# A change to a kernel

A Trainium2 kernel in Tile. Each change is traced through the code before it is run; then its result is given, and at the end why.

## The inputs

From the reference program:

~~~python
D_MODEL = 1024
BATCH = 1
SEQ = 256
DEPTH = 1
D_CONV = D_MODEL // 2
D_POOL = D_MODEL // 2
D_SC = D_MODEL // 2
CONV_A_K = 31
SC_K = 3
POOL_WINDOWS = (2, 4, 8, 16)
N_POOL_GROUPS = len(POOL_WINDOWS)
POOL_GROUP_DIM = D_POOL // N_POOL_GROUPS
POOL_OUT_DIM = D_MODEL // N_POOL_GROUPS
MAX_WINDOW = max(POOL_WINDOWS)
N_BRANCH = 3
PROJ_SPLITS = (D_CONV, 2 * D_CONV, 2 * D_CONV + D_POOL, 2 * D_CONV + D_POOL + D_SC,
               2 * D_CONV + D_POOL + 2 * D_SC, 2 * D_CONV + D_POOL + 3 * D_SC)
D_IN_PROJ = 2 * D_CONV + D_POOL + 3 * D_SC + N_BRANCH * D_MODEL
N_MEM = 256
XATTN_HEADS = 4
XATTN_HEAD_DIM = D_MODEL // XATTN_HEADS
MOE_GROUPS = 4
EXPERTS_PER_GROUP = 4
N_EXPERTS = MOE_GROUPS * EXPERTS_PER_GROUP
EXPERT_TOP_K = 2
D_EXPERT = D_MODEL // 4
EPS = 1e-6
DEPTH_2 = 2
N_MIXERS = 2
N_NSA_LAYERS = (DEPTH_2 + 1) // 2
N_DIFF_LAYERS = DEPTH_2 // 2
HEAD_DIM = 64
ROPE_DIM = HEAD_DIM // 4
ROPE_THETA = 500000.0
NSA_HEADS = D_MODEL // HEAD_DIM
def setup_inputs(seed=0):
    out = dict(first_inputs(seed))
    for name, value in second_inputs(seed + 1).items():
        if name != "x":
            out[name + "_2"] = value
    return out
def setup_inputs(seed=0):
    import zlib
    import numpy as np
    out = dict(_drawn_inputs(seed))
    spreads = {}
    factors = {'ln_a_g': 2.955,
     'ln_a_b': 2.871,
     'pool_scale': 4.573,
     'norm_x_g': 8.0,
     'norm_mem_g': 4.842,
     'b_rg': 8.0,
     'b_re': 8.0,
     'norm_f_g': 3.289,
     'ln_mix_g_2': 8.0,
     'ln_mlp_g_2': 2.886,
     'b_ada_2': 2.696,
     'nsa_b_gate_2': 8.0,
     'nsa_q_gain_2': 8.0,
     'nsa_k_gain_2': 8.0,
     'nsa_pe_k_2': 8.0,
     'nsa_pe_v_2': 3.385,
     'diff_q_gain_2': 8.0,
     'diff_k_gain_2': 8.0,
     'diff_lk1_2': 3.752,
     'diff_lq2_2': 8.0,
     'diff_lk2_2': 8.0,
     'diff_subln_g_2': 172.739}
    for name, (base, spread) in spreads.items():
        noise = np.random.default_rng([zlib.crc32(name.encode()), seed]).standard_normal(out[name].shape)
        drawn = base * np.exp(spread * noise) if base else spread * noise
        out[name] = __import__('jax').numpy.asarray(drawn.astype(out[name].dtype))
    for name, factor in factors.items():
        out[name] = (out[name] * factor).astype(out[name].dtype)
    return out
~~~

## The kernel

This version passes the check below. Parts that the changes do not touch are left out, as marked.

~~~python
import math
from contextlib import ExitStack
import numpy as np
import concourse.bass as bass
import concourse.tile as tile
from concourse import mybir
from concourse._compat import with_exitstack
from concourse.masks import make_identity
F32 = mybir.dt.float32
F32R = mybir.dt.float32r
BF = mybir.dt.bfloat16
I32 = mybir.dt.int32
AF = mybir.ActivationFunctionType
OP = mybir.AluOpType
AX = mybir.AxisListType
P = 128
S = 256
D = 1024
# ... lines 19 to 33 stand in the diff
    nc = tc.nc
    V, SC, G, T = nc.vector, nc.scalar, nc.gpsimd, nc.tensor
    cp = ctx.enter_context(tc.tile_pool(name="consts", bufs=1))
    wr = ctx.enter_context(tc.tile_pool(name="wraw", bufs=6))
    wh = ctx.enter_context(tc.tile_pool(name="whl", bufs=6))
    act = ctx.enter_context(tc.tile_pool(name="act", bufs=2))
    sm = ctx.enter_context(tc.tile_pool(name="small", bufs=4))
    dp = ctx.enter_context(tc.tile_pool(name="dram", bufs=1, space=bass.MemoryType.DRAM))
    pa = ctx.enter_context(tc.tile_pool(name="psum_ada", bufs=1, space=bass.MemoryType.PSUM, reuse_waits="tile"))
    psum = {}
    KIND = {"fm": "mm", "tm": "mm", "s0": "mm", "s1": "mm", "gu": "mm", "logits": "mm", "cmp": "mm",
            "ada": "ada", "ss": "ss", "o": "acc", "mo": "acc", "py": "acc"}
    def phase(**n):
        end_phase()
        psum["st"] = ExitStack()
        psum["pool"] = psum["st"].enter_context(tc.tile_pool(name="psum", bufs=1, space=bass.MemoryType.PSUM, reuse_waits="tile"))
# ... lines 50 to 54 left out
    def bank(name="ax"):
        tag = KIND.get(name, "ax")
        if tag == "ada":
            return pa.tile([P, 512], F32, name=name)
        if tag not in psum["n"]:
            tag = "acc" if tag == "ss" else "mm"
        return psum["pool"].tile([P, 512], F32, tag=tag, name=name, bufs=psum["n"][tag])
    def bcast_row(ap1d, n):
        return bass.AP(tensor=ap1d.tensor, offset=ap1d.offset, ap=[[0, P], [1, n]])
    fence = {}
    last = {}
    def behind(e, ins):
        if e in fence:
            tc.add_manual_dep(ins.ins, fence[e].ins.name, NOSYNC, reason="behind the norm")
        return ins
    def wfetch(parts, raw=None):
        raw = wr.tile([P, CH], F32, tag="raw", name="raw") if raw is None else raw
        for view, src in parts:
            last["w"] = nc.sync.dma_start(view(raw), src)
        return raw
    def wsplit(raw, n):
        hi = wh.tile([P, CH], F32R, tag="whi", name="whi")
        lo = wh.tile([P, CH], F32R, tag="wlo", name="wlo")
        behind("A", SC.activation(hi[:, :n], raw[:, :n], AF.Copy))
        last["lo"] = behind("V", V.tensor_tensor(lo[:, :n], raw[:, :n], hi[:, :n].bitcast(F32), op=OP.subtract))
        return hi, lo
    def wload(parts, n):
        return wsplit(wfetch(parts), n)
    class wmat:
# ... lines 84 to 96 left out
        def load(self, n=None):
            w2d, K, c0, cols = self.src
            while len(self.res) < K and n != 0:
                if not self.raws:
                    self.fetch(1)
                hl = wsplit(self.raws.pop(0), self.nk * cols)
# ... lines 103 to 108 left out
    def mm_fm(ps, w, x, xk, c, first, last, ncol=P, **kw):
# ... lines 110 to 113 left out
    def mm_tm(ps, xT, xk, t0, w, first, last):
        xh, xl = xT
        T.matmul(ps, xh[:, xk, t0:t0 + P], w[0], start=first, stop=False)
        T.matmul(ps, xh[:, xk, t0:t0 + P], w[1], start=False, stop=False)
        return T.matmul(ps, xl[:, xk, t0:t0 + P], w[0], start=False, stop=last)
    def fm_block(w2d, K, c0, x, w=None, first=False):
        w = w.load() if w else wmat(w2d, K, c0, 256)
        ps = bank("fm")
# ... lines 122 to 132 left out
    def tm_steps(w2d, c0, xT, emit, cols=512, w=None):
        w = w.load() if w else wmat(w2d, KD, c0, cols)
        for t in range(2):
            ps = bank("tm")
            for k in range(KD):
                fence["T"] = mm_tm(ps[:, :cols], xT, k, t * P, w[k], k == 0, k == KD - 1)
            tick()
            later(emit(t, ps))
            yield
    def tm_block(*a, **kw):
# ... lines 143 to 149 stand in the diff
        if next(gen, pending) is not pending:
            pending.append(gen)
# ... lines 152 to 159 left out
        live, gens, r = [], list(gens), 0
# ... lines 161 to 169 left out
                "V": V.tensor_tensor(lo, src, hi.bitcast(F32), op=OP.subtract)}
# ... lines 171 to 179 left out
    def newton(ss, y, h, t, scale, add=EPS, p=P):
        ln(t, ss, bias=epsc[:p, {EPS: 0, EPS * EPS: 1}[add]], scale=scale)
        V.tensor_scalar(h, ss, -0.5 * scale, -0.5 * add, op0=OP.mult, op1=OP.add)
        SC.activation(y, t, AF.Exp, scale=-0.5)
        V.tensor_tensor(t, y, y, op=OP.mult)
        V.tensor_tensor(t, t, h, op=OP.mult)
        V.scalar_tensor_tensor(y, t, 1.5, y, op0=OP.add, op1=OP.mult)
# ... lines 187 to 205 left out
    def rstd(ss, add=EPS):
# ... lines 207 to 209 left out
    class norm:
        def __init__(self, gA, gB=None, at=0):
            self.gA, self.gB = gA, gB
            self.ss = bank("ss")
            self.hT = act_pair("hT", at)
        def squares(self, c):
            xs = xT[:, 2 * c:2 * c + 2, :]
            sq = act.tile([P, 2, S], F32, tag="qs", name="qs", bufs=1) if c == 0 else nt("sq")
            if c < 3:
                SC.activation(sq, xs, AF.Square)
            else:
                for f in range(2):
                    SC.activation(sq[:, f, :], xs[:, f, :], AF.Square)
            yield
            if c == 0:
                self.qs = sq
            elif c < 3:
                V.tensor_tensor(self.qs, self.qs, sq, op=OP.add)
            if c >= 2:
                for f in range(2):
                    fence["T"] = T.matmul(self.ss[:, :S], ones, (sq if c == 3 else self.qs)[:, f, :],
                                          start=c == 2 and f == 0, stop=c == 3 and f == 1)
        def finish(self, add=EPS):
            for e in "AV":
                fence.pop(e, None)
            r = rstd(self.ss[:, :S], add)
            hi, lo = self.hT
            for k0, n in ((0, 1), (1, 1), (2, 2), (4, 2), (6, 2)):
                ks = slice(k0, k0 + n)
                h = nt("h")[:, :n, :]
                V.tensor_tensor(h, xT[:, ks, :], bc(r.unsqueeze(1), [n, S]), op=OP.mult)
                for f in range(n):
                    k = k0 + f
                    if self.gB is not None and k % 4 == 3:
                        V.tensor_scalar(h[:, f, :], h[:, f, :], self.gA[:, k:k + 1], self.gB[:, k:k + 1],
                                        op0=OP.mult, op1=OP.add)
                    elif self.gB is None:
                        SC.activation(h[:, f, :], h[:, f, :], AF.Copy, scale=self.gA[:, k:k + 1])
                    else:
                        SC.activation(h[:, f, :], h[:, f, :], AF.Identity, scale=self.gA[:, k:k + 1],
                                      bias=self.gB[:, k:k + 1])
                fence.update(hilo(hi[:, ks, :], lo[:, ks, :], h))
            return self.hT
    def resid(c, ps, gate=None, nx=None):
# ... lines 254 to 263 left out
    def to_fm(h, aT, t, g):
        hi, lo = aT
# ... lines 266 to 275 left out
    def out_first(aT, w, k1, k0=0, ps=None):
        ps = ps or bank("fm")
# ... lines 278 to 282 left out
    def out_proj(aT, w2d, nx, gate=None, ws=(), ps0=None, res=None):
# ... lines 284 to 300 left out
    def bc(a, shape):
        return a.to_broadcast([P] + shape)
# ... lines 303 to 305 left out
    G.iota(jp, pattern=[[1, P]], base=0, channel_multiplier=-1, allow_small_or_imprecise_dtypes=True)
# ... lines 307 to 310 left out
    cond = cp.tile([P, KD], F32, name="cond")
# ... lines 312 to 317 left out
        ps = bank()
# ... lines 319 to 325 left out
    ada_todo = [(i, s, kk) for i, s in ((0, SH1), (0, SC1), (0, G1), (0, SH2), (0, SC2), (0, G2), (1, SH1), (1, SC1),
                                        (1, SH2), (1, G1), (1, SC2), (1, G2)) for kk in range(KD)]
    ada_bank = pa.tile([P, 2, S], F32, name="ada")
    ada_ready = []
    ada_part = {}
    ada_done = []
    def ada_load(n, pool):
        for _ in range(n):
            if not ada_todo:
                return
            i, s, kk = ada_todo.pop(0)
            raw = pool.tile([P, D], F32, tag="ada", name="ada")
            behind("D", nc.sync.dma_start(raw, A["w_ada_2"][i, kk * P:(kk + 1) * P, s * D:(s + 1) * D]))
            ada_ready.append((i, s, kk, raw))
# ... lines 340 to 343 left out
    def ada_mm(n=1, pool=None):
        for _ in range(n):
            if not ada_ready:
                return
            i, s, kk, raw = ada_ready.pop(0)
            if kk == 0:
                ada_part.update(ps=ada_bank[:, len(ada_done) % 2, :], new=True, acc=None)
            if pool is not None:
                new = ada_part["acc"] is None
                if new:
                    ada_part["acc"] = pool.tile([P, D], F32, tag="adv", name="adv", bufs=1)
# ... lines 355 to 363 stand in the diff
                ada_part["new"] = False
            if kk == KD - 1:
                if ada_part["acc"] is not None:
                    ada_rows(ones[:, :32], ada_part["acc"], ada_part["new"], True)
                later(ada_end(i, s, ada_part["ps"]))
                ada_done.append((i, s))
# ... lines 370 to 382 left out
    def ada_step(n, pool, v=False):
        for _ in range(n):
            if not ada_ready:
                ada_load(1, pool)
            ada_mm(1, pool if v else None)
    def adaln(i, j, g):
        assert {(i, 3 * j + SH1), (i, 3 * j + SC1)} <= set(ada_read)
        m = modc[:, i, 24 * j:24 * j + 24]
        gA = cp.tile([P, KD], F32, name="gA")
        V.scalar_tensor_tensor(gA, m[:, 8:16], 1.0, g, op0=OP.add, op1=OP.mult)
        return gA, m[:, 0:8]
# ... lines 394 to 396 left out
    with tc.tile_pool(name="kv", bufs=1, reuse_waits="tile") as kvp:
# ... lines 398 to 411 left out
        with tc.tile_pool(name="mix", bufs=1, reuse_waits="tile") as mx:
# ... lines 413 to 434 left out
            for c in range(4):
                ps = turned(hs, "hT", c)
                for f in range(2):
                    k = 2 * c + f
                    fence["A"] = SC.activation(hT[0][:, k, :], ps[:, f, :], AF.Copy, scale=c0_[:, k:k + 1])
                    fence["V"] = V.scalar_tensor_tensor(hT[1][:, k, :], ps[:, f, :], c0_[:, k:k + 1],
                                                        hT[0][:, k, :].bitcast(F32), op0=OP.mult, op1=OP.subtract)
            for c in range(4):
                V.tensor_copy(xT[:, 2 * c:2 * c + 2, :], turned(xr, "fm", c))
            w1 = wmat(win, KD, 512, 256)
# ... lines 445 to 451 stand in the diff
                norm_rows(m, m)
                to_fm(m, aM, t, g_mem)
# ... lines 454 to 464 left out
            kk = cp.tile([P, 2, 8], F32, name="kk")
# ... lines 466 to 482 left out
            rows = mx.tile([37, 512], F32, tag="sg", name="rows", bufs=4)
# ... lines 484 to 518 left out
                sg = mx.tile([P, 2, S], F32, tag="sg", name="sg", bufs=4)
# ... lines 520 to 531 left out
                sg = mx.tile([P, 2, S], F32, tag="sg", name="cx", bufs=4)
# ... lines 533 to 535 left out
                cv = mx.tile([P, 2, S], F32, tag="sg", name="cv", bufs=4)
# ... lines 537 to 564 left out
            aT = []
            def conv_norm():
                onesc = mx.tile([P, P], F32, tag="sg", name="onesc", bufs=4)
# ... lines 568 to 579 left out
                lt = mx.tile([P, 2, S], F32, tag="sg", name="lt", bufs=4)
# ... lines 581 to 589 left out
                aT.extend(mx.tile([P, 4, S], F32R, tag="acT" + c, name="aL" + c) for c in "hl")
                hilo(*aT, acv)
            mf = mx.tile([P, KD, S], F32, name="mf")
            for o in range(4):
                g1 = proj(16 + o)
                s1 = mx.tile([P, 2, S], F32, tag="sg", name="s1", bufs=4)
# ... lines 596 to 606 left out
                s2 = mx.tile([P, 2, S], F32, tag="sg", name="s2", bufs=4)
                SC.activation(s2, g2, AF.Sigmoid)
                ps = fm_block(A["w_c_out"][0], 4, 256 * o, cT)
                V.tensor_tensor(s2, ps, s2, op=OP.mult)
                V.tensor_tensor(mo, mo, s2, op=OP.add)
# ... lines 612 to 618 stand in the diff
                SC.activation(s0, proj(12 + o), AF.Sigmoid)
                s0s.append(s0)
            drain()
            for o in range(4):
                if o >= 2:
                    s0 = mx.tile([P, 2, S], F32, tag="sg", name="s0", bufs=4)
                    SC.activation(s0, proj(12 + o), AF.Sigmoid)
                    s0s.append(s0)
                s0 = s0s[o]
                ps = fm_block(A["w_a_out"][0], 4, 256 * o, aT)
                mo = mf[:, 2 * o:2 * o + 2, :]
                V.tensor_tensor(s0, ps, s0, op=OP.mult)
                V.tensor_tensor(mo, mo, s0, op=OP.add)
                hilo(mT[0][:, 2 * o:2 * o + 2, :], mT[1][:, 2 * o:2 * o + 2, :], mo)
# ... lines 633 to 639 stand in the diff
            wq = wmat(A["w_xq"][0], KD, 0, 256)
            drain()
# ... lines 642 to 648 stand in the diff
                qT = xp.tile([P, 2, S], F32, name="qT")
                SC.activation(qT, ps, AF.Copy)
# ... lines 651 to 656 left out
                mxs = sm.tile([P, 2], F32, tag="xm", name="xm")
# ... lines 658 to 660 left out
                E = xp.tile([P, 2, S], F32, name="E")
# ... lines 662 to 682 left out
                hilo(oT[0][:, 2 * h:2 * h + 2, :], oT[1][:, 2 * h:2 * h + 2, :],
                     ps.rearrange("p (f q) -> p f q", f=2))
            grow = xp.tile([P, D], F32, name="grow", bufs=1)
# ... lines 686 to 693 stand in the diff
            with nc.allow_non_contiguous_dma(reason="router weights"):
                nc.sync.dma_start(wrt[:, :, 0:4], A["w_rg"][0].rearrange("(k p) c -> p k c", p=P))
                nc.sync.dma_start(wrt[:, :, 4:20], A["w_re"][0].rearrange("(k p) c -> p k c", p=P))
            V.tensor_tensor(wrt, wrt, bc(g_ffn.unsqueeze(2), [KD, 32]), op=OP.mult)
# ... lines 698 to 700 left out
            xM = act.tile([P, 2, D], F32, tag="aTh", name="xM")
            lgb, ssb = bank("logits"), bank("ss")
            rq = {}
            def resid_r(c, ps, gate, nx):
# ... lines 705 to 725 left out
                elif c < 3:
                    V.tensor_tensor(rq["qs"], rq["qs"], sq, op=OP.add)
                if c >= 2:
                    for f in range(2):
                        fence["T"] = T.matmul(ssb[32:64, :S], ones[:, :32], (sq if c == 3 else rq["qs"])[:, f, :],
                                              start=c == 2 and f == 0, stop=c == 3 and f == 1)
                V.tensor_tensor(xM[:, :, 256 * c:256 * c + 256], pz.rearrange("p (t d) -> p t d", t=2),
# ... lines 733 to 738 stand in the diff
            SC.activation(lf[0:32, :], lgb[:32, :S], AF.Copy)
            V.tensor_copy(lf[32:64, :], ssb[32:64, :S])
            pl = bank()
            for t in range(2):
                fence["T"] = T.transpose(pl[:, 64 * t:64 * t + 64], lf[:, t * P:(t + 1) * P], ident[:64, :64])
            pl = pl[:, :128].rearrange("p (t c) -> p t c", t=2)
            rM = inv_rms(pl[:, :, 32], 2, 1.0 / D, "rM", cp)
# ... lines 746 to 752 stand in the diff
        nc.sync.dma_start(r, bcast_row(ap1d, n))
# ... lines 754 to 758 left out
        V.reduce_sum(ss, sq, axis=AX.X)
        return inv_rms(ss, n, 1.0 / dim, tag)
    def head_norm(pool, dst, src, n, gain, tag):
        V.tensor_tensor(dst, src, gain, op=OP.mult)
        r = head_rstd(pool, src, n, 64, tag)
        V.tensor_tensor(dst, dst, bc(r.unsqueeze(2), [n, 64]), op=OP.mult)
    def rope(pool, dst, src, t, n):
        cb = bc(cos[:, t, :].unsqueeze(1), [n, 8])
        sb = bc(sin[:, t, :].unsqueeze(1), [n, 8])
        x1, x2 = src[:, :, 0:8], src[:, :, 8:16]
        u = [pool.tile([P, n, 8], F32, tag=f"ro{n}{j}", name="ro") for j in range(4)]
        V.tensor_tensor(u[0], x1, cb, op=OP.mult)
        V.tensor_tensor(u[1], x2, sb, op=OP.mult)
        V.tensor_tensor(u[2], x2, cb, op=OP.mult)
# ... lines 773 to 779 stand in the diff
        b128 = mp.tile([P, 4], F32, name="b128")
        for j in range(4):
            V.memset(w4[:, j:j + 1], float(4 - j))
            V.memset(b128[:, j:j + 1], float(128 * j))
        tri = mp.tile([P, P], F32, name="tri")
        G.affine_select(out=tri, in_=ones, pattern=[[1, P]], compare_op=OP.is_gt, fill=0.0, base=0,
                        channel_multiplier=-1)
        slot_i = mp.tile([P, 512], F32, name="slot_i")
        G.iota(slot_i, pattern=[[1, 512]], base=0, channel_multiplier=0, allow_small_or_imprecise_dtypes=True)
        def st(shape, name):
            return mp.tile([P] + shape, F32, name=name)
        lg = L[:, :, 0:4]
        def first_max(l, nm):
            m = st([2], nm + "m")
            V.reduce_max(m, l, axis=AX.X)
            oh = st([2, 4], nm + "o")
            V.tensor_tensor(oh, l, bc(m.unsqueeze(2), [2, 4]), op=OP.is_equal)
# ... lines 797 to 803 stand in the diff
        T.matmul(pr[:, 0:4], tri, goh[:, 0, :], start=True, stop=True)
        T.matmul(pr[:, 4:8], ones, goh[:, 0, :], start=True, stop=False)
# ... lines 806 to 818 stand in the diff
        V.reduce_sum(rnk, rk, axis=AX.X)
        V.tensor_tensor(rk, goh, bc(b128.unsqueeze(1), [2, 4]), op=OP.mult)
        slot = st([2], "slot")
        V.reduce_sum(slot, rk, axis=AX.X)
        V.tensor_tensor(slot, slot, rnk, op=OP.add)
        okm = st([2], "okm")
        V.tensor_scalar(okm, rnk, 128.0, None, op0=OP.is_lt)
        cmax = st([1], "cmax")
        V.reduce_max(cmax, pr[:, 8:12], axis=AX.X)
        over = mp.tile([P, 1], I32, name="over")
        V.tensor_scalar(over, cmax, 128.0, None, op0=OP.is_gt)
        ada_load(N_R, ad)
        def gating():
            dg = st([2, 4], "dg")
            V.tensor_tensor(dg, lg, bc(gm_.unsqueeze(2), [2, 4]), op=OP.subtract)
            SC.activation(dg, dg, AF.Exp)
            gs = st([2], "gs")
            V.reduce_sum(gs, dg, axis=AX.X)
            gv = st([2], "gv")
            V.reciprocal(gv, gs)
            le = st([2, 4, 4], "le")
            for t in range(2):
                V.tensor_tensor(le[:, t], L[:, t, 4:20].rearrange("p (g j) -> p g j", g=4),
                                bc(goh[:, t, :].unsqueeze(2), [4, 4]), op=OP.mult)
            ls = st([2, 4], "ls")
            for t in range(2):
                V.reduce_sum(ls[:, t, :], le[:, t].rearrange("p g j -> p j g"), axis=AX.X)
            m1, o1 = first_max(ls, "e1")
            V.scalar_tensor_tensor(ls, o1, -3.0e38, ls, op0=OP.mult, op1=OP.add)
            m2, o2 = first_max(ls, "e2")
            V.tensor_tensor(m2, m2, m1, op=OP.subtract)
            SC.activation(m2, m2, AF.Exp)
            dn = st([2], "dn")
            V.tensor_scalar(dn, m2, 1.0, None, op0=OP.add)
            V.reciprocal(dn, dn)
            V.tensor_tensor(dn, dn, gv, op=OP.mult)
# ... lines 855 to 889 stand in the diff
            for gi in range(4):
                for t in range(2):
                    T.matmul(ps[:, gi * 4:gi * 4 + 4], Pf[:, t, gi * P:(gi + 1) * P], o1[:, t, :],
                             start=t == 0, stop=t == 1)
            gsl = mp.tile([P, 16], F32, tag="gsl", name="gsl")
            V.tensor_copy(gsl, ps[:, :16])
            PT = mp.tile([P, 4, S], F32R, tag="PT", name="PT")
            for q in range(2):
                ps = bank()
                for j in range(2):
                    for t in range(2):
# ... lines 901 to 921 stand in the diff
                    log_exp()
                V.scalar_tensor_tensor(sg, ps[:, 0:256], gsl[:, E:E + 1], sg, op0=OP.mult, op1=OP.mult)
                V.tensor_tensor(sg, ps[:, 256:512], sg, op=OP.mult)
                yield
# ... lines 926 to 947 stand in the diff
                y = (mp.tile([P, D], F32R, tag="yh", name="yh"), mp.tile([P, D], F32R, tag="yl", name="yl"))
                for n in range(2):
# ... lines 950 to 955 stand in the diff
                        d = 2 * c + f
                        for hl in range(2):
                            T.matmul(po[:, f * S:(f + 1) * S], y[hl][:, d * P:(d + 1) * P], PT[:, gi, :],
                                     start=hl == 0, stop=hl == 1)
                    xs = xT[:, 2 * c:2 * c + 2, :]
                    V.tensor_tensor(xs, po.rearrange("p (f q) -> p f q", f=2), xs, op=OP.add)
                    if nx is not None and gi == 3:
                        if c == 0:
                            sqs.append(mp.tile([P, 4, 2, S], F32, tag="sq", name="sq"))
                            sqs.append(split)
                        sq = sqs[0][:, c]
                        SC.activation(sq, xs, AF.Square)
                        for f in range(2):
                            k = 2 * c + f
                            fence["T"] = T.matmul(nx.ss[:, :S], gfe[:, k:k + 1].to_broadcast([P, P]), sq[:, f, :], start=k == 0,
# ... lines 971 to 977 stand in the diff
                tc.add_manual_dep(ld.ins, Pm_ins.ins.name, NOSYNC, reason="behind the places")
        with tc.If(flag > 0, preferred_fallthrough_block=False):
            sl2 = st([2], "sl2")
# ... lines 981 to 988 stand in the diff
        gA, gB = adaln(0, 0, g_mix0)
        gfA = cp.tile([P, KD], F32, name="gfA")
# ... lines 991 to 997 stand in the diff
        fence["D"] = last["w"]
        ada_load(N_N, ad)
        hT = nx.finish(EPS * EPS)
        ss = bank("ss1")
        for k in range(KD):
            behind("T", T.matmul(ss[:, :S], ones, sqs[0][:, k // 2, k % 2, :], start=k == 0, stop=k == KD - 1))
        ada_mm(N_N)
# ... lines 1005 to 1014 left out
    def cmp_weights(w1, half):
        raw = ad.tile([P, CH], F32, tag="ada", name="rawc")
        r3 = raw.rearrange("p (k c) -> p k c", k=8)
        nc.sync.dma_start(r3, A[w1][0, half * 1024:half * 1024 + 1024, :].rearrange("(k p) c -> p k c", p=P))
        return r3
    w = A["nsa_w_in_2"][0]
    with ExitStack() as st2:
        ad = st2.enter_context(tc.tile_pool(name="ad4", bufs=B_N, reuse_waits="tile"))
        npl = st2.enter_context(tc.tile_pool(name="nsa", bufs=1, reuse_waits="tile"))
        nw = st2.enter_context(tc.tile_pool(name="nsw", bufs=2, reuse_waits="tile"))
        cl = st2.enter_context(tc.tile_pool(name="cmp", bufs=1, reuse_waits="tile"))
        if True:
# ... lines 1027 to 1031 left out
            behind("V", V.tensor_scalar(nbg, nbg, -1.0, None, op0=OP.mult))
# ... lines 1033 to 1092 left out
            if True:
                Z = act.tile([P, 2, 1056], F32, tag="aTh", name="Z")
                Zg = Z[:, :, 0:1024].rearrange("p k (g q) -> p k g q", g=4)
                def emit_c(t, ps):
# ... lines 1097 to 1104 left out
                    for kv in range(2):
# ... lines 1106 to 1112 left out
                        else:
                            SC.activation(Zg[64:128, kv, :, 127:255], z3[64:128], AF.Copy)
                def compress():
                    hid = cl.tile([P, 2, 4, 16], F32, name="hid")
                    behind("V", V.memset(hid, 0.0))
# ... lines 1118 to 1120 left out
                    nc.sync.dma_start(w2[:, 0, :], A["nsa_w_ck2_2"][0])
                    nc.sync.dma_start(w2[:, 1, :], A["nsa_w_cv2_2"][0])
# ... lines 1123 to 1129 stand in the diff
                                                     start=kt == 0, stop=kt == 15))
                        V.tensor_copy(pecol[:, kv:kv + 1], pc[:, 64:65])
# ... lines 1132 to 1144 left out
                    kc = cl.tile([64, 64], F32, name="kc")
# ... lines 1146 to 1171 left out
                    behind("V", V.memset(Vc, 0.0))
# ... lines 1173 to 1176 left out
                for kv, pe in enumerate(("nsa_pe_k_2", "nsa_pe_v_2")):
                    per = cl.tile([16, P], F32, tag="per", name="per", bufs=2)
                    nc.sync.dma_start(per, A[pe][0].rearrange("(k l) d -> k (l d)", l=2))
# ... lines 1180 to 1186 stand in the diff
                later(gate_block())
            PcT = npl.tile([P, 4, S], F32, name="PcT")
            def cmp_probs(t):
                al = nw.tile([P, 16], F32, tag="al", name="al")
                G.iota(al, pattern=[[16, 16]], base=31 - t * P, channel_multiplier=-1,
                       allow_small_or_imprecise_dtypes=True)
                mb = nw.tile([P, 16], F32, tag="mb", name="mb")
                behind("V", V.tensor_scalar(mb, al, 0.0, NEG, op0=OP.is_gt, op1=OP.mult))
                behind("V", V.tensor_scalar(al, al, 0.0, None, op0=OP.is_le))
# ... lines 1196 to 1225 left out
            wo += [wmat(A["nsa_w_out_2"][0], KD, 256 * c, 256, 0, 2) for c in (1, 2)]
# ... lines 1227 to 1233 stand in the diff
                b0 = 64 * (p_ % 2)
                n = (t + 1) * 256
                ss = [bank("s0"), bank("s1")]
                for hp in range(2):
                    q = qrT[:, 2 * p_ + hp, t * P:(t + 1) * P]
                    for k in (kTd, kTl):
                        T.matmul(ss[hp][:, :n], q, k[:, gi, 0:t + 1].rearrange("p a s q -> p (a s q)"), start=k is kTd,
# ... lines 1241 to 1248 left out
                if t == 0:
                    E0 = nw.tile([P, 2, 2, 1, P], F32, tag="s2", bufs=NS2, name="E0")
                    E = [E0[:, 0], E0[:, 1]]
                else:
                    E = [nw.tile([P, 2, 2, P], F32, tag="s2", bufs=NS2, name="E") for _ in range(2)]
# ... lines 1254 to 1286 left out
                for s in range(2):
                    for a in range(t + 1):
                        for hp in range(2):
                            T.matmul(o_[64 * hp:64 * hp + 64, :], vTM[:, a, s, gi, :], PT[hp, s, a],
                                     start=s == 0 and a == 0, stop=False, skip_group_check=True)
                T.matmul(o_, Vc[b0:b0 + 64, gi, :], PcT[b0:b0 + 64, gi, t * P:(t + 1) * P], start=False, stop=True,
                         skip_group_check=True)
                if t == 1:
# ... lines 1295 to 1303 stand in the diff
    def mlp(i, nx, ad):
        ada_load((N_M0, N_M1)[i], ad)
        ada_mm(1)
        w0 = wmat(A["w_mlp_in_2"][i], KD, 0, 256)
        drain()
        hT = nx.finish()
        ada_mm((N_M0, N_M1)[i] - 1)
        w1, w2_ = A["w_mlp_in_2"][i], A["w_mlp_out_2"][i]
        with tc.tile_pool(name="mlp", bufs=3, reuse_waits="tile") as mq:
# ... lines 1313 to 1336 left out
            for j in range(1, 16):
# ... lines 1338 to 1340 left out
                if i == 0:
                    for _ in range(2):
                        if left:
                            ada_load(1, ad)
                            left -= 1
                        if len(ada_ready) > (ADA_A if left else 0):
                            ada_mm(1, ad)
            nx = None
# ... lines 1349 to 1355 stand in the diff
        return nx
    def store(c):
        yield
        ps = bank()
# ... lines 1360 to 1365 left out
    with tc.tile_pool(name="ad2", bufs=B_M, reuse_waits="tile") as ad:
        nx = mlp(0, nx, ad)
# ... lines 1368 to 1372 left out
    with tc.tile_pool(name="ad5", bufs=4, reuse_waits="tile") as ad, tc.tile_pool(name="dif", bufs=1, reuse_waits="tile") as npl, tc.tile_pool(name="dfw", bufs=2, reuse_waits="tile") as nw:
        lv = npl.tile([P, 4, 64], F32, name="lv")
        for j, nm in enumerate(("lq1", "lk1", "lq2", "lk2")):
# ... lines 1376 to 1411 left out
        def values():
            for n in range(2):
                def emit_v(t, ps):
                    SC.activation(vM[:, t, 512 * n:512 * n + 512], ps, AF.Copy)
                    yield
                yield from tm_steps(w, 2048 + 512 * n, hT, emit_v)
                wo.extend(wmat(A["diff_w_out_2"][0], KD, 256 * c, 256, None if c == 0 else 0, 2 * min(c, 1))
# ... lines 1419 to 1425 stand in the diff
            r = head_rstd(nw, o3, 4, 128, "sr")
            on = nw.tile([P, 4, P], F32, tag="s2", bufs=NS2, name="on")
            V.tensor_tensor(on, o3, bc(r.unsqueeze(2), [4, P]), op=OP.mult)
# ... lines 1429 to 1435 left out
            hi, lo = (v[:, 2 * h2:2 * h2 + 2, :] for v in oT)
            fence["A"] = SC.activation(hi, z, AF.Copy, scale=slg)
            fence["V"] = V.scalar_tensor_tensor(lo, z, slg, hi.bitcast(F32), op0=OP.mult, op1=OP.subtract)
        def head(h):
# ... lines 1440 to 1454 left out
            E = [nw.tile([P, 2, (t + 1) * P], F32, tag="s2", bufs=NS2, name="E") for t in range(2)]
# ... lines 1456 to 1471 left out
            aT = nw.tile([P, 3, P], F32, tag="s2", bufs=NS2, name="aT")
# ... lines 1473 to 1481 left out
        def fill(r):
            if next(vs, vs) is vs:
                tick()
                if len(ada_todo) > N_M1:
                    ada_step(1, ad)
        skewed([head(h) for h in range(8)], fill)
        while len(ada_todo) > N_M1:
# ... lines 1489 to 1495 stand in the diff
    end_phase()
_INS = ['x', 'mem', 'norm_mix_g', 'w_in', 'conv_a_w', 'conv_a_b', 'ln_a_g', 'ln_a_b', 'w_a_out', 'w_pool_grp',
        'pool_scale', 'conv_c_w', 'w_c_out', 'w_o', 'norm_x_g', 'norm_mem_g', 'w_xq', 'w_xkv', 'w_xo', 'norm_ffn_g',
        'w_rg', 'b_rg', 'w_re', 'b_re', 'w_e_gate', 'w_e_up', 'w_e_down', 'norm_f_g', 'c_2', 'positions_2',
        'ln_mix_g_2', 'ln_mlp_g_2', 'w_ada_2', 'b_ada_2', 'w_mlp_in_2', 'w_mlp_out_2', 'nsa_w_in_2', 'nsa_b_gate_2',
        'nsa_q_gain_2', 'nsa_k_gain_2', 'nsa_pe_k_2', 'nsa_w_ck1_2', 'nsa_w_ck2_2', 'nsa_pe_v_2', 'nsa_w_cv1_2',
# ... lines 1502 to 1517 left out
~~~

## The check

Each version is built for the chip and then run in the instruction-level simulator with its race detector on. The run must end, and the outputs must be finite and agree with the reference within bounds. A version can fail by a data race, a semaphore race, a deadlock, NaN or inf, wrong values, a read of memory that it has not written, or a refusal by the build. The simulator fills memory that was never written with NaN and refuses most reads of bytes that still belong to an earlier tile. Tile gives a tile its slot at its first write; tiles of one tag take their slots in the order in which the code first writes them, while other ready work may be reordered; a deadlock over slots is found when the kernel is built.

## Change 1, to the kernel above

~~~diff
--- before.py
+++ after.py
@@ -19,15 +19,16 @@
 KD = 8
 CH = 1024
 NS2 = 8
-B_N = 2
+B_N = 4
 B_X, N_W, N_X = 10, 8, 8
 B_M, N_M0, N_V, N_D, N_M1 = 8, 8, 24, 8, 8
 ADA_A = 5
 N_R = 4
-N_P = 3
+N_P = 2
 N_N = 3
 EPS = 1e-6
 NEG = -1e30
+EA = 8
 NOSYNC = mybir.DependencyInfo(mybir.DependencyClass.NoSync, mybir.DependencyReason.DATA)
 @with_exitstack
 def two_blocks_kernel(ctx, tc, A, out):
@@ -143,7 +144,7 @@
         for _ in tm_steps(*a, **kw):
             pass
     def act_pair(name="aT", at=0):
-        return tuple(act.tile([P, KD * S + 32], F32R, tag="aT" + c, name=name + c)[:, at:at + KD * S]
+        return tuple(act.tile([P, KD * S + 256], F32R, tag="aT" + c, name=name + c)[:, at:at + KD * S]
                      .rearrange("p (k q) -> p k q", k=KD) for c in "hl")
     pending = []
     def later(gen):
@@ -355,9 +356,9 @@
                 for c in range(2):
                     acc, r = (v[:, 512 * c:512 * c + 512] for v in (ada_part["acc"], raw))
                     if new:
-                        V.tensor_scalar(acc, r, cond[:, kk:kk + 1], None, op0=OP.mult)
+                        behind("V", V.tensor_scalar(acc, r, cond[:, kk:kk + 1], None, op0=OP.mult))
                     else:
-                        V.scalar_tensor_tensor(acc, r, cond[:, kk:kk + 1], acc, op0=OP.mult, op1=OP.add)
+                        behind("V", V.scalar_tensor_tensor(acc, r, cond[:, kk:kk + 1], acc, op0=OP.mult, op1=OP.add))
             else:
                 ada_rows(cond[:, kk:kk + 1].to_broadcast([P, 32]), raw, ada_part["new"],
                          kk == KD - 1 and ada_part["acc"] is None)
@@ -445,7 +446,7 @@
             gc = cols(72, "gcols", vec("norm_mem_g"), vec("norm_x_g"), vec("norm_ffn_g"),
                       A["norm_f_g"].rearrange("(k p) -> k p", p=P), vec("pool_scale"), vec("ln_mix_g_2"), vec("ln_mlp_g_2"))
             g_mem, g_x, g_ffn, g_f, pscol, g_mix0, g_mix1, g_mlp0, g_mlp1 = (gc[:, 8 * j:8 * j + 8] for j in range(9))
-            aM = act_pair("memT", 4)
+            aM = act_pair("memT")
             for t in range(2):
                 m = rowt("memx")
                 nc.sync.dma_start(m, A["mem"][0, t * P:(t + 1) * P, :])
@@ -612,7 +613,7 @@
                 if o == 2:
                     drain()
                     later(conv_norm())
-            mT = act_pair("mT", 12)
+            mT = act_pair("mT", 8)
             s0s = []
             for o in range(2):
                 s0 = mx.tile([P, 2, S], F32, tag="sg", name="s0", bufs=4)
@@ -633,7 +634,7 @@
         phase(mm=3, ax=3, ss=1)
         with tc.tile_pool(name="xa", bufs=2, reuse_waits="tile") as xp, tc.tile_pool(name="ad", bufs=B_X, reuse_waits="tile") as ad:
             log_exp()
-            nx = norm(g_x, at=2)
+            nx = norm(g_x, at=8)
             out_proj(mT, A["w_o"][0], nx)
             ada_load(N_W, ad)
             ada_mm(1)
@@ -642,7 +643,7 @@
             hT = nx.finish()
             ada_mm(N_W - 1)
             ada_load(N_X, ad)
-            oT = act_pair("oT", 24)
+            oT = act_pair("oT", 16)
             scale = 256 ** -0.5
             def head(h):
                 ps = fm_block(A["w_xq"][0], KD, 256 * h, hT, None if h else wq, h == 0)
@@ -686,8 +687,8 @@
             nc.sync.dma_start(grow, bcast_row(A["norm_ffn_g"][0], D))
             skewed([head(h) for h in range(4)])
             def gate_up(E, kc):
-                return [(lambda r, u=u: r.rearrange("p (k u f) -> p k u f", k=2, u=2)[:, :, u, :],
-                         A[nm][0, E, kc * 256:kc * 256 + 256, :].rearrange("(k p) f -> p k f", p=P))
+                return [(lambda r, u=u: r.rearrange("p (u k f) -> p u k f", k=2, u=2)[:, u],
+                         A[nm][0, E, kc * 256:kc * 256 + 256, :].rearrange("(p k) f -> p k f", k=2))
                         for u, nm in enumerate(("w_e_gate", "w_e_up"))]
             wrt = xp.tile([P, KD, 32], F32, name="wrt", bufs=1)
             G.memset(wrt, 0.0)
@@ -733,6 +734,8 @@
                                 bc(grow[:, 256 * c:256 * c + 256].unsqueeze(1), [2, S]), op=OP.mult)
             out_proj(oT, A["w_xo"][0], None, res=resid_r)
             pre = [wfetch(gate_up(i // 4, i % 4)) for i in range(6)]
+            split0 = [wsplit(r, CH) for r in pre[:4]]
+            pre += [wfetch(gate_up(i // 4, i % 4)) for i in range(6, 10)]
             drain()
             ada_mm(1)
             lf = xp.tile([64, S], F32, name="lf", bufs=1)
@@ -746,7 +749,7 @@
             L = cp.tile([P, 2, 20], F32, name="L")
             for t in range(2):
                 V.scalar_tensor_tensor(L[:, t, :], pl[:, t, 0:20], rM[:, t:t + 1], brt, op0=OP.mult, op1=OP.add)
-            ada_mm(N_X - 1)
+            ada_mm(3)
     bp = ctx.enter_context(tc.tile_pool(name="b2", bufs=1))
     def row64(ap1d, name, n=64):
         r = bp.tile([P, n], F32, name=name)
@@ -773,7 +776,7 @@
         V.tensor_tensor(u[3], x1, sb, op=OP.mult)
         V.tensor_tensor(dst[:, :, 0:8], u[0], u[1], op=OP.subtract)
         V.tensor_tensor(dst[:, :, 8:16], u[2], u[3], op=OP.add)
-    with (tc.tile_pool(name="ad3", bufs=5, reuse_waits="tile") as ad,
+    with (tc.tile_pool(name="ad3", bufs=4, reuse_waits="tile") as ad,
           tc.tile_pool(name="moe", bufs=1, reuse_waits="tile") as mp):
         phase(mm=2, ax=2, acc=2, ss=1)
         w4 = mp.tile([P, 4], F32, name="w4")
@@ -797,7 +800,7 @@
             V.tensor_tensor(oh, oh, bc(w4.unsqueeze(1), [2, 4]), op=OP.mult)
             r = st([2], nm + "r")
             V.reduce_max(r, oh, axis=AX.X)
-            V.tensor_tensor(oh, oh, bc(r.unsqueeze(2), [2, 4]), op=OP.is_equal)
+            fence["H"] = V.tensor_tensor(oh, oh, bc(r.unsqueeze(2), [2, 4]), op=OP.is_equal)
             return m, oh
         gm_, goh = first_max(lg, "g")
         pr = bank("rank")
@@ -806,13 +809,18 @@
         T.matmul(pr[:, 4:8], tri, goh[:, 1, :], start=False, stop=True)
         T.matmul(pr[:, 8:12], ones, goh[:, 0, :], start=True, stop=False)
         T.matmul(pr[:, 8:12], ones, goh[:, 1, :], start=False, stop=True)
+        ada_mm(N_X - 4)
         hM = (mp.tile([P, 2, D], F32R, name="hMh"), mp.tile([P, 2, D], F32R, name="hMl"))
-        for t in range(2):
-            for c in range(2):
-                hi, lo = (v[:, t, 512 * c:512 * c + 512] for v in hM)
+        for c in range(2):
+            for t in range(2):
+                hi = hM[0][:, t, 512 * c:512 * c + 512]
                 xm = xM[:, t, 512 * c:512 * c + 512]
                 SC.activation(hi, xm, AF.Copy, scale=rM[:, t:t + 1])
-                V.scalar_tensor_tensor(lo, xm, rM[:, t:t + 1], hi.bitcast(F32), op0=OP.mult, op1=OP.subtract)
+        def rows_lo(t, c):
+            hi, lo = (v[:, t, 512 * c:512 * c + 512] for v in hM)
+            return V.scalar_tensor_tensor(lo, xM[:, t, 512 * c:512 * c + 512], rM[:, t:t + 1], hi.bitcast(F32),
+                                          op0=OP.mult, op1=OP.subtract)
+        behind("H", rows_lo(0, 0))
         rk = st([2, 4], "rk")
         V.tensor_tensor(rk, pr[:, 0:8].rearrange("p (t g) -> p t g", t=2), goh, op=OP.mult)
         rnk = st([2], "rnk")
@@ -855,35 +863,33 @@
             V.tensor_tensor(m2, m2, dn, op=OP.mult)
             V.tensor_tensor(o1, o1, bc(dn.unsqueeze(2), [2, 4]), op=OP.mult)
             V.tensor_tensor(o2, o2, bc(m2.unsqueeze(2), [2, 4]), op=OP.mult)
-            V.tensor_tensor(o1, o1, o2, op=OP.add)
-            return o1
+            return o1, V.tensor_tensor(o1, o1, o2, op=OP.add)
         sqb = mp.tile([P, 2, CH], F32, tag="sq", name="pre")
-        for i in range(6, 6 + N_P):
-            pre.append(wfetch(gate_up(i // 4, i % 4), sqb[:, i - 6, :] if i < 8 else ad.tile([P, CH], F32, tag="ada", name="pre")))
+        for i in range(10, 10 + N_P):
+            pre.append(wfetch(gate_up(i // 4, i % 4), sqb[:, i - 10, :]))
         def places(slot, okm, name):
             Pm = mp.tile([P, 2, 512], F32R, name=name)
             for t in range(2):
                 ins = V.tensor_scalar(Pm[:, t, :], slot_i, slot[:, t:t + 1], okm[:, t:t + 1],
                                       op0=OP.is_equal, op1=OP.mult)
             return Pm, ins
-        def moe_pass(Pm, nx=None, pre=(), wraw=None):
+        def moe_pass(Pm, nx=None, wtile=None):
             Pf = Pm.bitcast(F32)
             xg = []
-            def gather(gp):
-                pr = act_pair("xg", (8, 16)[gp])
-                xg.append(pr)
-                for d in range(8):
-                    ps = bank()
-                    for hl in range(2):
-                        for t in range(2):
-                            fence["T"] = T.matmul(ps[:, hl * S:(hl + 1) * S], hM[hl][:, t, d * P:(d + 1) * P],
-                                                  Pm[:, t, gp * S:(gp + 1) * S], start=t == 0, stop=t == 1)
-                    ah = SC.activation(pr[0][:, d, :], ps[:, 0:S], AF.Copy)
-                    vl = V.tensor_copy(pr[1][:, d, :], ps[:, S:2 * S])
-                    if gp == 0 and d in (0, 3):
-                        fence["A"], fence["V"] = ah, vl
-            gather(0)
-            o1 = gating()
+            def gather(gp, d):
+                if d == 0:
+                    xg.append(act_pair("xg"))
+                cs = slice(256 * (d // 2) + d % 2, 256 * (d // 2) + 256, 2)
+                ps = bank()
+                for hl in range(2):
+                    for t in range(2):
+                        fence["T"] = T.matmul(ps[:, hl * S:(hl + 1) * S], hM[hl][:, t, cs],
+                                              Pm[:, t, gp * S:(gp + 1) * S], start=t == 0, stop=t == 1)
+                SC.activation(xg[gp][0][:, d, :], ps[:, 0:S], AF.Copy)
+                V.tensor_copy(xg[gp][1][:, d, :], ps[:, S:2 * S])
+            for d in range(8):
+                gather(0, d)
+            o1, gated = gating()
             if nx is not None:
                 ada_mm(N_R)
             ps = bank()
@@ -901,21 +907,28 @@
                         T.transpose(ps[:, j * S + t * P:j * S + (t + 1) * P],
                                     Pf[:, t, (2 * q + j) * P:(2 * q + j + 1) * P], ident)
                 V.tensor_copy(PT[:, 2 * q:2 * q + 2, :], ps.rearrange("p (j q) -> p j q", j=2))
-            gather(1)
             py = {}
             def expert(E):
                 gi, e = divmod(E, 4)
                 xe = xg[gi // 2]
                 s0 = (gi % 2) * P
-                wgu = []
+                if E == 1:
+                    fence["V"] = gated
+                ps = bank("gu")
                 for kc in range(4):
                     i = 4 * E + kc
-                    hl = wsplit(pre[i] if i < len(pre) else wfetch(gate_up(E, kc), wraw and wraw()), CH)
-                    for k in range(2):
-                        wgu.append(tuple(w[:, k * 512:(k + 1) * 512] for w in hl))
-                ps = bank("gu")
-                for k in range(8):
-                    mm_tm(ps, xe, k, s0, wgu[k], k == 0, k == 7)
+                    if wtile:
+                        hl = wtile(gate_up(E, kc))
+                    elif i < len(split0):
+                        hl = split0[i]
+                    else:
+                        hl = wsplit(pre[i] if i < len(pre) else wfetch(gate_up(E, kc)), CH)
+                    for j in range(2):
+                        k = 2 * kc + j
+                        mm_tm(ps.rearrange("p (u f) -> p u f", u=2), xe, k, s0,
+                              [w.rearrange("p (u k f) -> p u k f", k=2, u=2)[:, :, j, :] for w in hl], k == 0, k == 7)
+                if E < 8:
+                    gather(1, E)
                 sg = mp.tile([P, 256], F32, tag="sg", name="sg", bufs=2)
                 SC.activation(sg, ps[:, 0:256], AF.Sigmoid)
                 if E == 15 and nx is not None:
@@ -926,22 +939,20 @@
                 pt = bank()
                 for f in range(2):
                     T.transpose(pt[:, f * P:(f + 1) * P], sg[:, f * P:(f + 1) * P], ident)
-                aT = (mp.tile([P, 2, P], F32R, tag="eah", name="eah", bufs=2),
-                      mp.tile([P, 2, P], F32R, tag="eal", name="eal", bufs=2))
+                aT = tuple(mp.tile([P, 2 * P + 32], F32R, tag="ea" + c, name="ea" + c, bufs=2)[:, EA:EA + 2 * P]
+                           .rearrange("p (f q) -> p f q", f=2) for c in "hl")
                 split = hilo(aT[0], aT[1], pt[:, :256].rearrange("p (f q) -> p f q", f=2))
                 if E == 15 and nx is not None:
                     fence.update(split)
                 yield
-                if wraw:
-                    wd = [wsplit(wfetch([(lambda r: r, A["w_e_down"][0, E, k * P:(k + 1) * P, :])], wraw()), 1024)
-                          for k in range(2)]
-                else:
+                if not wtile:
                     wd = wmat(A["w_e_down"][0, E], 2, 0, 1024)
                 if e == 0:
                     py[gi] = [bank("py") for _ in range(2)]
                 for k in range(2):
+                    hl = wtile([(lambda r: r, A["w_e_down"][0, E, k * P:(k + 1) * P, :])]) if wtile else wd[k]
                     for n in range(2):
-                        mm_tm(py[gi][n], aT, k, 0, tuple(w[:, 512 * n:512 * n + 512] for w in wd[k]),
+                        mm_tm(py[gi][n], aT, k, 0, tuple(w[:, 512 * n:512 * n + 512] for w in hl),
                               e == 0 and k == 0, e == 3 and k == 1)
                 if e < 3:
                     return
@@ -950,6 +961,9 @@
                     cs = slice(512 * n, 512 * n + 512)
                     split = hilo(y[0][:, cs], y[1][:, cs], py[gi][n])
                 yield
+                if E == 11:
+                    yield
+                    yield
                 for c in range(4):
                     po = bank("po")
                     for f in range(2):
@@ -971,7 +985,8 @@
                                      stop=k == KD - 1)
             skewed([expert(E) for E in range(16)])
         drain()
-        Pm, Pm_ins = places(slot, okm, "Pm")
+        Pm, fence["H"] = places(slot, okm, "Pm")
+        Pm_ins = behind("H", rows_lo(1, 0))
         loads, (flag,) = nc.values_load_multi_w_load_instructions(over[0:1, 0:1], min_val=0, max_val=1)
         for ld in loads:
             if ld.ins.engine == Pm_ins.ins.engine:
@@ -981,8 +996,18 @@
             ok2 = st([2], "ok2")
             V.tensor_scalar(sl2, slot, -128.0, None, op0=OP.add)
             V.tensor_scalar(ok2, rnk, 128.0, None, op0=OP.is_ge)
-            moe_pass(places(sl2, ok2, "Pm2")[0], wraw=lambda: mp.tile([P, CH], F32, tag="rawx", name="rawx"))
+            def wtile(parts):
+                raw = wfetch(parts, mp.tile([P, CH], F32, tag="rawx", name="rawx"))
+                hi, lo = (mp.tile([P, CH], F32R, tag="whx" + c, name="whx" + c) for c in "hl")
+                SC.activation(hi, raw, AF.Copy)
+                V.tensor_tensor(lo, raw, hi.bitcast(F32), op=OP.subtract)
+                return hi, lo
+            for t in range(2):
+                rows_lo(t, 1)
+            moe_pass(places(sl2, ok2, "Pm2")[0], wtile=wtile)
         fence.clear()
+        for t in range(2):
+            rows_lo(t, 1)
         gfe = cp.tile([P, KD], F32, name="gfe")
         V.tensor_tensor(gfe, g_f, g_f, op=OP.mult)
         V.tensor_scalar(gfe, gfe, EPS, None, op0=OP.add)
@@ -991,7 +1016,7 @@
         V.tensor_tensor(gfA, g_f, gA, op=OP.mult)
         sqs = []
         nx = norm(gfA, gB)
-        moe_pass(Pm, nx, pre)
+        moe_pass(Pm, nx)
         wc = wmat(A["nsa_w_in_2"][0], KD, 1024, 512, 2)
         fence.update(sqs[1])
         wc.load(1)
@@ -1123,7 +1148,7 @@
                     for kv, w1 in enumerate(("nsa_w_ck1_2", "nsa_w_cv1_2")):
                         pc = bank("cmp")
                         for half in range(2):
-                            r3 = cmp_weights(w1, half)
+                            r3 = cw.pop(0)
                             for k in range(8):
                                 kt = 8 * half + k
                                 behind("T", T.matmul(pc[:, :65], r3[:, k, :], Z[:, kv, 2 * kt:2 * kt + 1025:16],
@@ -1180,7 +1205,9 @@
                     ps = bank()
                     T.transpose(ps[:, :16], per, ident[:16, :16])
                     V.tensor_copy(Z[:, kv, 1024:1056:2], ps[:, :16])
+                cw = [cmp_weights("nsa_w_ck1_2", half) for half in range(2)]
                 q_block(0)
+                cw += [cmp_weights("nsa_w_cv1_2", half) for half in range(2)]
                 q_block(1)
                 later(compress())
                 later(rescale())
@@ -1227,7 +1254,7 @@
             tick()
             tick()
             ada_step(0, ad)
-            oT = act_pair("oT", 28)
+            oT = act_pair("oT", 16)
             po = {}
             def att(p_, t):
                 gi = p_ // 2
@@ -1295,9 +1322,12 @@
                     fence.update(hilo(oT[0][:, p_, :], oT[1][:, p_, :], po[p_][:, :S]))
             def fill(r):
                 tick()
-                if len(ada_todo) > 56:
-                    ada_step(1, ad)
+                if ada_ready:
+                    ada_mm(1)
+                ada_load(min(B_N - len(ada_ready), len(ada_todo) - 56), ad)
+            ada_load(B_N, ad)
             skewed([att(p_, t) for p_ in range(8) for t in range(2)], fill)
+            ada_mm(len(ada_ready))
             drain()
     nx = norm(*adaln(0, 1, g_mlp0), at=16)
     out_proj(oT, A["nsa_w_out_2"][0], nx, gate(0, 0), wo)
@@ -1349,7 +1379,7 @@
             if i == 0:
                 assert not ada_ready
                 ada_load(N_D, ad)
-                nx = norm(*adaln(1, 0, g_mix1), at=4)
+                nx = norm(*adaln(1, 0, g_mix1))
             down((14, us[14]), (15, us[15]))
             if i == 1:
                 drain()
@@ -1419,7 +1449,7 @@
                           for c in ((0,), (1, 2))[n])
         wo = []
         vs = values()
-        oT = act_pair("oT", 20)
+        oT = act_pair("oT", 16)
         po = {}
         def finish(h2):
             o3 = po[h2].rearrange("p (b d) -> p b d", b=4)
@@ -1489,7 +1519,7 @@
             ada_step(1, ad)
         ps = out_first(oT, wo[0], 6)
         drain()
-    nx = norm(*adaln(1, 1, g_mlp1), at=8)
+    nx = norm(*adaln(1, 1, g_mlp1), at=16)
     out_proj(oT, A["diff_w_out_2"][0], nx, gate(1, 0), wo, ps)
     with tc.tile_pool(name="ad6", bufs=B_M, reuse_waits="tile") as ad:
         mlp(1, nx, ad)
~~~

### Trace

1. The hunks, in order.
 - Constants: `B_N` 2 to 4, `N_P` 3 to 2, new `EA = 8`.
 - `act_pair`: tiles grow from 2080 to 2304 columns on tags `aTh`/`aTl`; several `at` offsets change.
 - `ada_mm`: both V accumulations go through `behind("V", ...)`.
 - `gate_up`: the raw layout becomes (u k f) and row order "(p k)".
 - Prefetch: 4 early splits `split0` (tags `whi`/`wlo`), 4 further `raw` fetches, and `ada_mm(3)` instead of 7.
 - MoE head: `ad3` 5 to 4 slots, `fence["H"]`, `ada_mm(N_X - 4)`, and `lo` of `hM` written piecewise by `rows_lo`.
 - `moe_pass`: `gather(gp, d)` per d with stride-2 columns; `gather(1, E)` inside `expert`; `wtile`; padded `eah`/`eal`; two more yields at E = 11.
 - Around the `If`: `rows_lo(1, 0)` before it, `rows_lo(t, 1)` inside it and again after it.
 - Compression: `cw` holds 4 loads in `ad4`.
 - NSA `fill`: new ada loop.
 - `oT` and norm offsets change.

2. `act_pair` offsets. The largest printed `at` is 16, and 16 + 2048 = 2064, below 2304. `Z` has 2 * 1056 = 2112 columns and fits the same slot. The `aTh` slot grows by 192 columns (768 B) and `aTl` by 224 (896 B), two slots each, 3328 B in all. `B_N` adds 8 KiB in its phase. The total cannot be formed from the printed lines.

3. Does the new row order still contract matching rows? The weight tile kc holds row `kc*256 + 2p + j` at [p, u, j, f]. `gather` takes `slice(256*(d//2) + d%2, 256*(d//2)+256, 2)`:
 - d = 0: columns 0, 2, ..., 254, so 128.
 - d = 3: 257, ..., 511, so 128.
 - d = 7: 769, ..., 1023, so 128.

 In `expert`, k = 2*kc + j equals d. Partition p of `xe` at k is column 256*kc + j + 2p, the same row. The moving operand [P, 2, 256] goes to a [P, 2, 256] view of one 512-column bank. The values agree.

4. Indices of `pre`. Six fetches, then 6..9, then 10 and 11 in `sqb[:, 0]` and `sqb[:, 1]`. `split0` covers 0..3 and frees four `raw` slots for 6..9. E = 0 uses `split0`, E = 1 uses pre[4..7], E = 2 uses pre[8..11], and E = 3 fetches. `whi` holds 4 of 6 slots across the `If`. Inside the `If`, `wtile` uses its own tags `rawx`, `whxh`, `whxl`, so the four held slots do not block it there.

5. `hM[1]` before its reads. The `If` pass reads all of it: (0,0) and (1,0) are written before, (0,1) and (1,1) inside. The main pass has (0,1) and (1,1) after the `If`. Every quarter is written on both paths, so no unwritten read arises.

6. What does the deferred `rows_lo` keep alive? `rows_lo` reads `xM[:, t, 512 * c:512 * c + 512]`, and `xM = act.tile([P, 2, D], F32, tag="aTh", name="xM")`. The pool is `act`, `bufs=2`, so `aTh` has two slots. Earlier, the last reader of `xM` stood in the loop before the routing. Now the last accessors are the two `rows_lo(t, 1)` calls after `fence.clear()`, behind the whole `If`. A tile's release depends on all its accessors, so `xM` holds one of the two slots throughout the `If`.

7. Tag `aTh` inside the `If`. Slot A holds `xM`. Slot B held `oT`, last read by `out_proj`, and goes to xg[0] at `gather(0, 0)`. At E = 0, `if E < 8: gather(1, E)` with d = 0 calls `act_pair("xg")` for xg[1], whose first write is `SC.activation(xg[1][0][:, 0, :], ...)`. It needs a third slot. Either `xM` or xg[0] must be released first.

8. Can `xM` be released? Its last readers write `hM[1]` after the `If`, while the matmuls of both gathers inside the `If` read `hM[1]`, and inner `rows_lo` calls write the same bytes. Those are WAR and WAW edges from inside the `If` to the later calls. The `If` is also scheduled as one unit with nothing from outside interleaved. The later reads cannot precede it, so slot A stays held.

9. Can xg[0] be released while xg[1] is unwritten? `xe = xg[gi // 2]` is xg[0] for E = 0..7, so its last reader is the mm_tm group of E = 7. Could that run ahead of the first copy of `gather(1, 0)`? PSUM in this phase is `mm=2, ax=2, acc=2, ss=1`.
 - `gather(1, 0)` takes an `ax` bank that only the blocked copies free.
 - `gather(1, 1)` in E = 1 takes the other.
 - E = 0's `pt = bank()` is also `ax` and needs one of them back. Whatever the exact interleave, the banks are first written in code order, and at most one `ax` request can pass before or between those gathers without release.
 - The transposes into `pt` are the last readers of `sg` (bufs=2). With them blocked, a third `sg` is not granted, the gate/up banks (two in `mm`) are not freed, and a fifth expert cannot start its group.

 E = 7 cannot be reached, so xg[0] is never released. The cycle is closed: xg[1] waits for xg[0], and xg[0] waits for E = 7, which waits for banks held by copies into xg[1].

10. Does the main pass share this? There the final `rows_lo(t, 1)` calls come before `moe_pass(Pm, nx)`, so `xM` is released and xg[0], xg[1] get both slots. The deadlock belongs to the overflow pass, but that pass is traced whatever `flag` holds at run time, and a slot cycle is found at build.

11. `ada_mm` counts. `ada_load(N_X, ad)` makes 8. The printed calls use 1 + 3 inside the `with`; `ada_mm(N_X - 4)` uses the other 4 after pool `ad` has closed and `ad3` and `moe` have opened. How the builder treats accesses after a pool's exit is not shown, so this is a second, weaker risk.

12. Remaining places, briefly. `EA` slices 8..264 of 288 columns, in bounds. `cw` holds four tiles with `B_N` = 4 and pops them in k, k, v, v order, matching the loop. In `fill`, `min(B_N - len(ada_ready), len(ada_todo) - 56)` can fall to 0, and `range` then does nothing.

13. Weighing. The layout change, prefetch indices and partial `lo` writes all close. The two-slot `aTh` tag with `xM` live across the `If` does not: three tiles must be live with two slots, on every schedule. The closed-pool reads and the space total are only possible faults. The forecast is a deadlock over slots, found when the kernel is built.

Verdict before the run: it deadlocks (chance of passing: 10 in 100).

### Result

The version deadlocked.

~~~text
DeadlockException: Deadlock detected!
Tile xgh_4288 (needed by I-4295, InstActivation from kernel.py::888) is waiting for a slot of tag 'aTh' of pool 'act' (bufs=2); all of that tag's slots are held by xM_3606, xgh_4113.
Tile ax_4365 (needed by I-4366, InstMatmult from kernel.py::941) is waiting for a slot of tag 'ax' (without tag= or offset=, a tile's tag is its name) of pool 'psum' (bufs=2); all of that tag's slots are held by ax_4290, ax_4354.
Tile sg_4432 (needed by I-4433, InstActivation from kernel.py::933) is waiting for a slot of tag 'sg' (without tag= or offset=, a tile's tag is its name) of pool 'moe' (bufs=2); all of that tag's slots are held by sg_4297, sg_4361.
Tile rawx_4470 (needed by I-4471, InstDMACopy from kernel.py::74) is waiting for a slot of tag 'rawx' (without tag= or offset=, a tile's tag is its name) of pool 'moe' (bufs=1); all of that tag's slots are held by rawx_4457.
Tile whxh_4459 (needed by I-4461, InstActivation from kernel.py::1002) is waiting for a slot of tag 'whxh' (without tag= or offset=, a tile's tag is its name) of pool 'moe' (bufs=1); all of that tag's slots are held by whxh_4447.
If the tiles on a line above must be live at the same time, raise bufs= for their tag or give some of them another tag.
  line 1544, in kernel: with tile.TileContext(nc, schedule_with_timeline_sim=True) as tc:
~~~

## Trying a fix

Steps 6 to 9 found this fault. In the first line of the message xgh_4288, the first write of gather(1, 0), waits for 'aTh' with bufs=2, held by xM_3606 and xgh_4113. The rows_lo(t, 1) calls after the If keep xM alive, so both c = 1 quarters must be written before it.

~~~diff
--- before.py
+++ after.py
@@ -988,4 +988,6 @@
         Pm, fence["H"] = places(slot, okm, "Pm")
         Pm_ins = behind("H", rows_lo(1, 0))
+        for t in range(2):
+            behind("H", rows_lo(t, 1))
         loads, (flag,) = nc.values_load_multi_w_load_instructions(over[0:1, 0:1], min_val=0, max_val=1)
         for ld in loads:
@@ -1003,10 +1005,6 @@
                 V.tensor_tensor(lo, raw, hi.bitcast(F32), op=OP.subtract)
                 return hi, lo
-            for t in range(2):
-                rows_lo(t, 1)
             moe_pass(places(sl2, ok2, "Pm2")[0], wtile=wtile)
         fence.clear()
-        for t in range(2):
-            rows_lo(t, 1)
         gfe = cp.tile([P, KD], F32, name="gfe")
         V.tensor_tensor(gfe, g_f, g_f, op=OP.mult)
~~~

The last accesses of xM now stand before the If, and both passes read a complete hM[1], so xM is released and xg[1] gets its slot. The waits on ax, sg, rawx and whxh hang on that one and should go with it. No tile is added. What remains is a fault that the deadlock hid: the pool closed before ada_mm(N_X - 4), or slots in the compression phase. These weigh less than the cure. Chance of passing: 82 in 100.

The patched version passed the check.

The run confirms the cure under the check alone, since the patched version was not run on a chip: all listed waits are gone and no second fault shows. The patch gives up the deferral of the two c = 1 quarters past the `If`; the rest of the change stays. "must be written before it" is too strong: a third `aTh` slot would also break this cycle, its space untested. No other printed place shows the slip.

## Why change 1 failed

A tile holds its slot until all its accessors finish, which is Tile's rule and is stated in step 6. The `If` is scheduled as one unit, so a reader coded behind it that must wait for its gathers holds the slot all through it. Before the change `xM` was read only before the `If`, so xg[0] and xg[1] had both slots.

On a chip. The build stops while the instructions are being ordered, so no program exists and nothing reaches a chip.

The trace in hindsight. Steps 6 to 9 decided it, and they hold.

Step 9 partly guessed the interleave ("at most one `ax` request can pass"); the message shows both `ax` slots held, likely by the two gathers, and adds a nearer stop through `whxh` and `rawx` that the step did not name. Its conclusion stands.

Step 11's doubt, four `ada_mm` reads after pool `ad` closes (8 loaded, 1 + 3 used inside), also stands in the patched version, which passed, so the check accepts it. The space doubt of step 2 is settled too: the patched version keeps the larger tiles.

To carry over. When a change moves a tile's last reader past a block that is scheduled as one unit, count the live tiles of that tag inside the block against `bufs`, including a second tile that is requested while the first is still to be read.
